# Feed-forward causal convolution: the last tap and bias move from the Vector engine to the Scalar engine, with a new pair of semaphores

A Trainium2 kernel in raw Bass, reviewed for correctness before it was run.

## The reference

~~~python
import jax, jax.numpy as jnp
from jax import lax
import numpy as np
D_MODEL = 1024
BATCH = 1
SEQ = 512
DEPTH = 2
DEC_BATCH = 8
DEC_SEQ = 8
PAST_LEN = 4096
PAGE_SIZE = 128
POOL_WINDOWS = (2, 4, 8, 16)
POOL_GROUPS = 4
POOL_GW = D_MODEL // 16
POOL_W = POOL_GROUPS * POOL_GW
POOL_KEEP = max(POOL_WINDOWS) - 1
MLA_HEADS = 8
QK_NOPE = D_MODEL // 16
QK_ROPE = D_MODEL // 32
V_HEAD = D_MODEL // 16
Q_LORA = 3 * D_MODEL // 8
KV_LORA = D_MODEL // 4
ROPE_THETA = 10000.0
MLA_SCALE = (QK_NOPE + QK_ROPE) ** -0.5
Q_BLOCK = 128
GM_CHUNK = 128
GM_GROUPS = 4
GM_GC = D_MODEL // 16
GM_W = GM_GROUPS * GM_GC
D_FF = ((8 * D_MODEL // 3 + 255) // 256) * 256
CONV_W = 3
N_GATES = 3
IN_SIZES = (POOL_W, Q_LORA, KV_LORA, QK_ROPE, GM_W, GM_W, N_GATES * D_MODEL)
IN_COLS = sum(IN_SIZES)
IN_SPLITS = tuple(int(v) for v in np.cumsum(IN_SIZES)[:-1])
ALPHA = (2.0 * DEPTH) ** 0.25
BETA = (8.0 * DEPTH) ** -0.25
RMS_EPS = 1e-6
LN_EPS = 1e-5
kernel_name = "hybrid_pool_mla_gmlp_deepnorm_step"
def rmsnorm(x, g):
    xf = x.astype(jnp.float32)
    y = xf * lax.rsqrt(jnp.mean(xf * xf, axis=-1, keepdims=True) + RMS_EPS)
    return (y * g).astype(x.dtype)
def layernorm(x, g, b):
    xf = x.astype(jnp.float32)
    mu = jnp.mean(xf, axis=-1, keepdims=True)
    xc = xf - mu
    var = jnp.mean(xc * xc, axis=-1, keepdims=True)
    return (xc * lax.rsqrt(var + LN_EPS) * g + b).astype(x.dtype)
def rope(x, pos):
    half = x.shape[-1] // 2
    inv = ROPE_THETA ** (-jnp.arange(half, dtype=jnp.float32) / half)
    ang = pos.astype(jnp.float32)[:, None] * inv[None, :]
    cos = jnp.cos(ang)[:, None, :]
    sin = jnp.sin(ang)[:, None, :]
    x1 = x[..., :half].astype(jnp.float32)
    x2 = x[..., half:].astype(jnp.float32)
    return jnp.concatenate([x1 * cos - x2 * sin, x1 * sin + x2 * cos], axis=-1).astype(x.dtype)
def pool_mix(z_pre, z, pos, pool_w, pool_scale):
    B, T, _ = z.shape
    P = z_pre.shape[1]
    ext = jnp.concatenate([z_pre.astype(z.dtype), z], axis=1)
    ef = ext.astype(jnp.float32)
    c = jnp.pad(jnp.cumsum(ef, axis=1), ((0, 0), (1, 0), (0, 0)))
    means = []
    for gi, w in enumerate(POOL_WINDOWS):
        sl = slice(gi * POOL_GW, (gi + 1) * POOL_GW)
        s = c[:, P + 1:P + 1 + T, sl] - c[:, P + 1 - w:P + 1 - w + T, sl]
        cnt = jnp.minimum(pos + 1, w).astype(jnp.float32)[None, :, None]
        means.append(s / cnt)
    d = (jnp.concatenate(means, axis=-1) - ef[:, P:]).astype(z.dtype)
    d = d.reshape(B, T, POOL_GROUPS, POOL_GW)
    y = jnp.einsum("btgc,gcd->btgd", d, pool_w).reshape(B, T, POOL_W) * pool_scale
    return y, ext[:, -POOL_KEEP:]
def mla_attend(q_lat, q_pe, q_pos, ckv, kpe, k_pos):
    s = (jnp.einsum("bqhc,bkc->bhqk", q_lat, ckv, preferred_element_type=jnp.float32)
         + jnp.einsum("bqhr,bkr->bhqk", q_pe, kpe, preferred_element_type=jnp.float32)) * MLA_SCALE
    s = jnp.where(k_pos[None, None, None, :] <= q_pos[None, None, :, None], s, -jnp.inf)
    p = jax.nn.softmax(s, axis=-1).astype(ckv.dtype)
    return jnp.einsum("bhqk,bkc->bqhc", p, ckv)
def prompt_attend(q_lat, q_pe, ckv, kpe, pos):
    B, S = q_lat.shape[0], q_lat.shape[1]
    nb = S // Q_BLOCK
    qlb = q_lat.reshape(B, nb, Q_BLOCK, MLA_HEADS, KV_LORA).swapaxes(0, 1)
    qpb = q_pe.reshape(B, nb, Q_BLOCK, MLA_HEADS, QK_ROPE).swapaxes(0, 1)
    posb = pos.reshape(nb, Q_BLOCK)
    def blk(args):
        ql, qp, qpos = args
        return mla_attend(ql, qp, qpos, ckv, kpe, pos)
    o = lax.map(blk, (qlb, qpb, posb))
    return o.swapaxes(0, 1).reshape(B, S, MLA_HEADS, KV_LORA)
def sample_attend(q_lat, q_pe, ckv, kpe, q_pos, ckv_past, kpe_past):
    keys_c = jnp.concatenate([ckv_past.astype(ckv.dtype), ckv], axis=1)
    keys_r = jnp.concatenate([kpe_past.astype(kpe.dtype), kpe], axis=1)
    k_pos = jnp.arange(keys_c.shape[1], dtype=jnp.int32)
    return mla_attend(q_lat, q_pe, q_pos, keys_c, keys_r, k_pos)
def gmlp_mix(u, v, v_g, v_b, w_s, b_s):
    B, T, _ = u.shape
    vn = layernorm(v, v_g, v_b)
    L = min(T, GM_CHUNK)
    nc = T // L
    ws = jnp.tril(w_s[:, :L, :L])
    vc = vn.reshape(B, nc, L, GM_GROUPS, GM_GC)
    s = jnp.einsum("gts,bnsgc->bntgc", ws, vc) + b_s[:, :L].T[None, None, :, :, None]
    return u * s.reshape(B, T, GM_W), vn
def token_mixer(h, pos, pool_pre, attend, lw):
    B, T, _ = h.shape
    z = h @ lw["w_in"]
    a_in, cq, ckv, kr, u, v, g = jnp.split(z, IN_SPLITS, axis=-1)
    ya, pool_tail = pool_mix(pool_pre, a_in, pos, lw["pool_w"], lw["pool_scale"])
    ya = ya @ lw["w_pool_out"]
    cq = rmsnorm(cq, lw["q_norm_g"])
    q = (cq @ lw["w_uq"]).reshape(B, T, MLA_HEADS, QK_NOPE + QK_ROPE)
    q_pe = rope(q[..., QK_NOPE:], pos)
    q_lat = jnp.einsum("bthn,chn->bthc", q[..., :QK_NOPE], lw["w_uk"])
    ckv = rmsnorm(ckv, lw["kv_norm_g"])
    kpe = rope(kr[:, :, None, :], pos)[:, :, 0, :]
    o_lat = attend(q_lat, q_pe, ckv, kpe)
    yb = jnp.einsum("bthc,chv->bthv", o_lat, lw["w_uv"]).reshape(B, T, MLA_HEADS * V_HEAD)
    yb = yb @ lw["w_mla_out"]
    yc, v_rows = gmlp_mix(u, v, lw["v_norm_g"], lw["v_norm_b"], lw["w_spatial"], lw["b_spatial"])
    yc = yc @ lw["w_gmlp_out"]
    gates = jax.nn.sigmoid(g.reshape(B, T, N_GATES, D_MODEL).astype(jnp.float32)).astype(h.dtype)
    m = gates[:, :, 0] * ya + gates[:, :, 1] * yb + gates[:, :, 2] * yc
    return m @ lw["w_out"], (ckv, kpe, pool_tail, v_rows)
def conv_ffn(h, prefix, w_up, conv_w, conv_b, w_down):
    a = h @ w_up
    T = a.shape[1]
    ext = jnp.concatenate([prefix.astype(a.dtype), a], axis=1)
    c = conv_b + conv_w[0] * ext[:, 0:T]
    for k in range(1, CONV_W):
        c = c + conv_w[k] * ext[:, k:k + T]
    gate, up = jnp.split(c, 2, axis=-1)
    y = (jax.nn.silu(gate) * up) @ w_down
    return y, ext[:, -(CONV_W - 1):]
def setup_inputs(seed: int = 0) -> dict:
    key = jax.random.key(seed)
    ks = iter(jax.random.split(key, 40))
    f32 = jnp.float32
    n_pages = PAST_LEN // PAGE_SIZE
    n_used = DEC_BATCH * n_pages
    n_pool = n_used + n_used // 4
    def nrm(shape, scale):
        return jax.random.normal(next(ks), shape, f32) * scale
    def gain(shape):
        return 1.0 + 0.1 * jax.random.normal(next(ks), shape, f32)
    x_prompt = nrm((BATCH, SEQ, D_MODEL), 1.0)
    x_sample = nrm((DEC_BATCH, DEC_SEQ, D_MODEL), 1.0)
    cache_ckv = nrm((DEPTH, n_pool, PAGE_SIZE, KV_LORA), 1.0)
    cache_kpe = nrm((DEPTH, n_pool, PAGE_SIZE, QK_ROPE), 1.0)
    state_pool = nrm((DEPTH, DEC_BATCH, POOL_KEEP, POOL_W), 1.0)
    state_ffn = nrm((DEPTH, DEC_BATCH, CONV_W - 1, 2 * D_FF), 1.0)
    perm = jax.random.permutation(next(ks), n_pool)
    page_table = perm[:n_used].reshape(DEC_BATCH, n_pages).astype(jnp.int32)
    return {
        "x_prompt": x_prompt,
        "x_sample": x_sample,
        "cache_ckv": cache_ckv,
        "cache_kpe": cache_kpe,
        "state_pool": state_pool,
        "state_ffn": state_ffn,
        "page_table": page_table,
        "w_in": nrm((DEPTH, D_MODEL, IN_COLS), D_MODEL ** -0.5),
        "pool_w": nrm((DEPTH, POOL_GROUPS, POOL_GW, POOL_GW), POOL_GW ** -0.5),
        "pool_scale": gain((DEPTH, POOL_W)),
        "w_pool_out": nrm((DEPTH, POOL_W, D_MODEL), POOL_W ** -0.5),
        "q_norm_g": gain((DEPTH, Q_LORA)),
        "w_uq": nrm((DEPTH, Q_LORA, MLA_HEADS * (QK_NOPE + QK_ROPE)), Q_LORA ** -0.5),
        "kv_norm_g": gain((DEPTH, KV_LORA)),
        "w_uk": nrm((DEPTH, KV_LORA, MLA_HEADS, QK_NOPE), KV_LORA ** -0.5),
        "w_uv": nrm((DEPTH, KV_LORA, MLA_HEADS, V_HEAD), KV_LORA ** -0.5),
        "w_mla_out": nrm((DEPTH, MLA_HEADS * V_HEAD, D_MODEL), (MLA_HEADS * V_HEAD) ** -0.5),
        "v_norm_g": gain((DEPTH, GM_W)),
        "v_norm_b": nrm((DEPTH, GM_W), 0.02),
        "w_spatial": nrm((DEPTH, GM_GROUPS, GM_CHUNK, GM_CHUNK), GM_CHUNK ** -0.5),
        "b_spatial": gain((DEPTH, GM_GROUPS, GM_CHUNK)),
        "w_gmlp_out": nrm((DEPTH, GM_W, D_MODEL), GM_W ** -0.5),
        "w_out": nrm((DEPTH, D_MODEL, D_MODEL), BETA * D_MODEL ** -0.5),
        "ln1_g": gain((DEPTH, D_MODEL)),
        "ln1_b": nrm((DEPTH, D_MODEL), 0.02),
        "w_up": nrm((DEPTH, D_MODEL, 2 * D_FF), D_MODEL ** -0.5),
        "conv_w": nrm((DEPTH, CONV_W, 2 * D_FF), CONV_W ** -0.5),
        "conv_b": nrm((DEPTH, 2 * D_FF), 0.02),
        "w_down": nrm((DEPTH, D_FF, D_MODEL), BETA * D_FF ** -0.5),
        "ln2_g": gain((DEPTH, D_MODEL)),
        "ln2_b": nrm((DEPTH, D_MODEL), 0.02),
    }
def reference(x_prompt, x_sample, cache_ckv, cache_kpe, state_pool, state_ffn, page_table,
              w_in, pool_w, pool_scale, w_pool_out, q_norm_g, w_uq, kv_norm_g, w_uk, w_uv,
              w_mla_out, v_norm_g, v_norm_b, w_spatial, b_spatial, w_gmlp_out, w_out,
              ln1_g, ln1_b, w_up, conv_w, conv_b, w_down, ln2_g, ln2_b):
    B, S, _ = x_prompt.shape
    DB, T, _ = x_sample.shape
    ps = cache_ckv.shape[2]
    n_pages = page_table.shape[1]
    past = n_pages * ps
    pos_p = jnp.arange(S, dtype=jnp.int32)
    pos_s = past + jnp.arange(T, dtype=jnp.int32)
    xp, xs = x_prompt, x_sample
    ckv_p_l, kpe_p_l, ckv_s_l, kpe_s_l = [], [], [], []
    pool_p_l, pool_s_l, ffn_p_l, ffn_s_l, gv_s_l = [], [], [], [], []
    for l in range(DEPTH):
        lw = {"w_in": w_in[l], "pool_w": pool_w[l], "pool_scale": pool_scale[l],
              "w_pool_out": w_pool_out[l], "q_norm_g": q_norm_g[l], "w_uq": w_uq[l],
              "kv_norm_g": kv_norm_g[l], "w_uk": w_uk[l], "w_uv": w_uv[l],
              "w_mla_out": w_mla_out[l], "v_norm_g": v_norm_g[l], "v_norm_b": v_norm_b[l],
              "w_spatial": w_spatial[l], "b_spatial": b_spatial[l],
              "w_gmlp_out": w_gmlp_out[l], "w_out": w_out[l]}
        mix_p, (ckv_p, kpe_p, tail_p, _) = token_mixer(
            xp, pos_p, jnp.zeros((B, POOL_KEEP, POOL_W), xp.dtype),
            lambda ql, qp, c, k: prompt_attend(ql, qp, c, k, pos_p), lw)
        xp = layernorm(ALPHA * xp + mix_p, ln1_g[l], ln1_b[l])
        ffn_p, conv_tail_p = conv_ffn(xp, jnp.zeros((B, CONV_W - 1, 2 * D_FF), xp.dtype),
                                      w_up[l], conv_w[l], conv_b[l], w_down[l])
        xp = layernorm(ALPHA * xp + ffn_p, ln2_g[l], ln2_b[l])
        ckv_past = cache_ckv[l, page_table].reshape(DB, past, KV_LORA)
        kpe_past = cache_kpe[l, page_table].reshape(DB, past, QK_ROPE)
        mix_s, (ckv_s, kpe_s, tail_s, v_s) = token_mixer(
            xs, pos_s, state_pool[l],
            lambda ql, qp, c, k: sample_attend(ql, qp, c, k, pos_s, ckv_past, kpe_past), lw)
        xs = layernorm(ALPHA * xs + mix_s, ln1_g[l], ln1_b[l])
        ffn_s, conv_tail_s = conv_ffn(xs, state_ffn[l], w_up[l], conv_w[l], conv_b[l], w_down[l])
        xs = layernorm(ALPHA * xs + ffn_s, ln2_g[l], ln2_b[l])
        ckv_p_l.append(ckv_p)
        kpe_p_l.append(kpe_p)
        ckv_s_l.append(ckv_s)
        kpe_s_l.append(kpe_s)
        pool_p_l.append(tail_p)
        pool_s_l.append(tail_s)
        ffn_p_l.append(conv_tail_p)
        ffn_s_l.append(conv_tail_s)
        gv_s_l.append(v_s)
    n_new_pages = (B * S) // ps
    new_ckv_prompt = jnp.stack(ckv_p_l).reshape(DEPTH, n_new_pages, ps, KV_LORA)
    new_kpe_prompt = jnp.stack(kpe_p_l).reshape(DEPTH, n_new_pages, ps, QK_ROPE)
    new_ckv_sample = jnp.stack(ckv_s_l)
    new_kpe_sample = jnp.stack(kpe_s_l)
    new_pool_prompt = jnp.stack(pool_p_l)
    new_pool_sample = jnp.stack(pool_s_l)
    new_ffn_prompt = jnp.stack(ffn_p_l)
    new_ffn_sample = jnp.stack(ffn_s_l)
    new_gmlp_v_sample = jnp.stack(gv_s_l)
    return (xp, xs, new_ckv_prompt, new_kpe_prompt, new_ckv_sample, new_kpe_sample,
            new_pool_prompt, new_pool_sample, new_ffn_prompt, new_ffn_sample, new_gmlp_v_sample)
_drawn_inputs = setup_inputs
def setup_inputs(seed=0):
    import zlib
    import numpy as np
    out = dict(_drawn_inputs(seed))
    spreads = {}
    factors = {'cache_ckv': 8.0, 'cache_kpe': 8.0, 'q_norm_g': 8.0, 'v_norm_b': 3.007, 'conv_b': 6.681}
    for name, (base, spread) in spreads.items():
        noise = np.random.default_rng([zlib.crc32(name.encode()), seed]).standard_normal(out[name].shape)
        drawn = base * np.exp(spread * noise) if base else spread * noise
        out[name] = __import__('jax').numpy.asarray(drawn.astype(out[name].dtype))
    for name, factor in factors.items():
        out[name] = (out[name] * factor).astype(out[name].dtype)
    return out
~~~

## The kernel before

This version passed the check below.

Parts that the change does not touch are left out, as marked.

~~~python
from contextlib import ExitStack
import concourse.bass as bass
from concourse import mybir
F32 = mybir.dt.float32
F32R = mybir.dt.float32r
I32 = mybir.dt.int32
ALU = mybir.AluOpType
ACT = mybir.ActivationFunctionType
AX = mybir.AxisListType
P = 128
D = 1024
DT = D // P
SEQ = 512
DB, DS = 8, 8
NS = DB * DS
T = SEQ + NS
HT = T // 2
DEPTH = 2
PAGES = 32
WINDOWS = (2, 4, 8, 16)
KEEP = max(WINDOWS) - 1
HEADS, NOPE, ROPE, VH = 8, 64, 32, 64
QL, KL = 384, 256
QT, KT = QL // P, KL // P
FF = 2816
FT = FF // P
FH = FT // 2
SCALE = float((NOPE + ROPE) ** -0.5)
ALPHA = float((2.0 * DEPTH) ** 0.25)
RMS_EPS, LN_EPS = 1e-6, 1e-5
NEG = -1.0e30
# ... lines 32 to 34 left out
EXTP = KEEP + SEQ
EXTS = KEEP + DS
EXT = EXTP + DB * EXTS
CVP, CVS = 2 + SEQ, 2 + DS
CV = CVP + DB * CVS
GP = 2
NG = PAGES // GP
NQ = 4
NU2 = DB * NG // NQ
HP = P // 2
ROPE_AT = (0, 2, 1, 3)
ROW = 2 * KL + HP
KEYS_AT = ROW
FROW = ROW + 4 * P
W_IN, W_UQ, W_MIX, W_OUT, W_FFN = 0, 12, 14, 46, 54
W_HALF = 2 * FH + DT
NW = W_FFN + 2 * W_HALF
UW = FH * P
WSTEP = 128
IN_FIRST = (0, 1, 2, 3, 4, 10)
UP_FIRST = (0, 2, 4)
U_INA, U_IN, U_UQ, U_MIX, U_OUT, U_UPA = 0, 6, 18, 20, 52, 68
U_FFN, U_DOWN = (74, 104), (96, 126)
NU = 142
M_INA, M_IN, M_UQ, M_MIX, M_OUT, M_UPA = 0, 3, 9, 12, 36, 44
M_FFN, M_DOWN = (47, 62), (58, 73)
NM = 81
# ... lines 62 to 76 left out
RAW_OF = [_slots(u)[0] for u in range(NU)] * DEPTH
SPLIT_OF = [_slots(u)[1] for u in range(NU)] * DEPTH
LANDING = [RAW_OF[:u + 1].count(RAW_OF[u]) for u in range(DEPTH * NU)]
RAW_BEFORE = [max([v for v in range(u) if RAW_OF[v] == RAW_OF[u]], default=None) for u in range(DEPTH * NU)]
C_PS, C_QG, C_KG, C_VG, C_VB, C_1G, C_1B, C_2G, C_2B = 0, 2, 5, 7, 9, 11, 19, 27, 35
C_CW, C_CB = 43, 43 + 3 * 2 * FT
NPAR = C_CB + 2 * FT
N_STORES = 7
B_SP, B_WS, B_PW, B_BS, B_BD = 0, 2 * DB * KEEP, 2 * DB * KEEP + 512, 2 * DB * KEEP + 768, 2 * DB * KEEP + 1024
BRANCH_W = B_BD + 4 * NS
N_MEET = 1
CONST_COLS = [("ident", 128), ("rot", 128), ("cos", T), ("sin", T), ("triu", 128), ("cmask", 128),
              ("two_i", 64), ("bmask", 64), ("ones", 128), ("sel", 512), ("swap", 128),
              ("ramp", 32), ("invw", 2), ("maskn", 256), ("pmod", 1), ("rmask", 3)]
CONST_W = sum(n for _, n in CONST_COLS)
def build(nc, x_t, x_save, cache_wide, page_table, branch_in, w_uk, w_ukt, w_uv, state_ffn_t, params,
# ... lines 93 to 95 left out
    with ctx:
        TB = T * 4
# ... lines 98 to 116 left out
        X = at("X", [P, DT, T], F32, r_x)
        XS2 = at("XS2", [P, DT, 2, T], F32R, r_xs)
        XH, XL = XS2[:, :, 0, :], XS2[:, :, 1, :]
        LSQ = at("LS2", [P, DT, 2, T], F32, r_xs)[:, :, 1, :]
        Z = at("Z", [P, 10, T], F32, r_z)
        CQH = at("CQH", [P, QT, T], F32R, r_xs)
        CQL = at("CQL", [P, QT, T], F32R, r_xs + 3 * TB)
        QR = at("QR", [P, 2, T], F32, r_xs + 6 * TB)
        ROT = at("ROT", [P, 3, T], F32, r_xs + 8 * TB)
        QNH = at("QNH", [P, 4, T], F32R, r_m)
        QNL = at("QNL", [P, 4, T], F32R, r_m + 4 * TB)
        QPE = at("QPE", [P, 2, T], F32, r_m + 8 * TB)
        KPF = at("KPF", [P, T], F32, r_m + 10 * TB)
        o = r_m + 11 * TB
        QS = at("QS", [P, 4, NS], F32, o); o += 4 * NS * 4
        CKS = at("CKS", [P, KT, NS], F32, o); o += KT * NS * 4
        VN = at("VN", [NS, KL], F32, o); o += KL * 4
        CKH = at("CKH", [P, KT, T], F32R, o); o += KT * TB
        CKL = at("CKL", [P, KT, T], F32R, o); o += KT * TB
        QSPZ1 = at("QSPZ1", [P, 512], F32, o); o += 2048
        assert o <= r_m + 17 * TB
        OAC = at("OAC", [P, DB, KL], F32, r_m + 17 * TB)
        o = r_m
        SQ = at("SQ", [P, 3, T], F32, o); o += 3 * TB
        T2 = at("T2", [P, 2, EXT], F32, o); o += 2 * EXT * 4
        RS = at("RS", [P, 3, T], F32, o); o += 3 * TB
        VT = at("VT", [P, 5, 256], F32, o); o += 5120
        WST = at("WST", [P, 4, P], F32, o); o += 2048
        BDW = at("BDW", [NS, 4, NS], F32, o); o += 1024
        T1 = at("T1", [P, 2, EXT], F32, o); o += 2 * EXT * 4
        EX = at("EX", [P, 2, EXT], F32, o); o += 2 * EXT * 4
        o = max(o, r_m + 17 * TB)
        BRI = at("BRI", [P, BRANCH_W], F32, o); o += BRANCH_W * 4
        assert o <= r_m + 2 * FH * TB
        SQV = at("SQV", [P, 2, T], F32, o); o += 2 * TB
        assert o <= r_m + 2 * FH * TB
        DD = at("DD", [P, 2, T], F32, r_t)
        YA = at("YA", [P, 2, T], F32, r_y)
        YC = at("YC", [P, 2, T], F32, r_y + 2 * TB)
        YL = at("YL", [P, 4, T], F32R, r_y)
        OLS = at("OLS", [P, KT, 512], F32, r_m)
        WUK2 = at("WUK2", [P, KT, 512], F32, r_q)
        WUKT = at("WUKT", [P, 4, KL], F32, r_q + 4096)
        KNH = at("KNH", [P, 4, SEQ], F32R, r_q)
        QSF = at("QSF", [P, KT, 512], F32, r_q + 8192)
        QSPZ0 = at("QSPZ0", [P, 512], F32, r_q + 12288)
        WUV = at("WUV", [P, KT, 512], F32, r_q + 14336)
        QSP = (QSPZ0, QSPZ1)
        RAW = [at(f"RAW{n}", [P, NQ, FROW], F32, o) for n, o in
# ... lines 166 to 168 left out
        KNL = at("KNL", [P, 4, SEQ], F32R, o); o += 8192
        PP = at("PP", [P, 2, SEQ], F32, o); o += 4096
        QSR = at("QSR", [P, KT, 512], F32, o); o += 4096
# ... lines 172 to 174 left out
        PT = at("PT", [P, 4, P], F32, o); o += 2048
        assert o <= r_z + 11 * TB
        DG = at("DG", [P, DB, NS], F32, r_t)
        PRB = at("PRB", [P, 512], F32, r_t)
        o = r_t + 2048
        NMX = at("NMX", [P, DB, 5], F32, o); o += DB * 5 * 4
        SU = at("SU", [P, DB, 4], F32, o); o += DB * 16
        AL = at("AL", [P, DB, 4], F32, o); o += DB * 16
        LR = at("LR", [P, DB], F32, o); o += DB * 4
        MXI = at("MXI", [P, 4], F32, o); o += 16
        SUI = at("SUI", [P, 4], F32, o); o += 16
        CMB = at("CMB", [P, 2, DB], F32, o); o += 2 * DB * 4
        CDF = at("CDF", [P, 2, DB], F32, o); o += 2 * DB * 4
        CEX = at("CEX", [P, 2, DB], F32, o); o += 2 * DB * 4
        CWT = at("CWT", [P, 2, DB], F32, o); o += 2 * DB * 4
        VT8 = at("VT8", [P, 4, 512], F32, r_m + 11 * TB + (4 + KT) * NS * 4 + KL * 4)
        WUKH = at("WUKH", [P, KT, 512], F32R, r_z)
        WUKL = at("WUKL", [P, KT, 512], F32R, r_z + 6 * TB)
        WUVL = at("WUVL", [P, KT, 512], F32R, r_z + 4096)
        WUVH = at("WUVH", [P, KT, 512], F32R, r_z + 8 * TB)
        MAX = at("MAX", [P, 2, 16, 2], F32, r_t + 4096)
        SUM = at("SUM", [P, 2, 16, 2], F32, r_t + 4096 + 256)
        YBH = at("YBH", [P, 4, T], F32R, r_z)
        YBL = at("YBL", [P, 4, T], F32R, r_z + 4 * TB)
        SIG = at("SIG", [P, 3, T], F32, r_z + 8 * TB)
        YH = at("YH", [P, 4, T], F32R, r_q)
        MX = at("MX", [P, T], F32, r_q + 4 * TB)
        MT = at("MT", [P, T], F32, r_q + 5 * TB)
        MH = at("MH", [P, DT, T], F32R, r_m)
        ML = at("ML", [P, DT, T], F32R, r_m + DT * TB)
        XS = at("XS", [P, T], F32, r_q)
        RN = at("RN", [P, T], F32, r_q + TB)
        SS = at("SS", [P, T], F32, r_q + 2 * TB)
        SFT = at("SFT", [P, 2 * FT, 16], F32, r_z + 22528)
        o = r_z
        EB = at("EB", [P, 2, CV], F32, o); o += 2 * CV * 4
        CC = at("CC", [P, 2, CV], F32, o); o += 2 * CV * 4
        SL = at("SL", [P, CV], F32, o); o += CV * 4
        HX = at("HX", [P, T], F32, o); o += TB
        STASH = at("STASH", [P, 6, HT], F32, o); o += 6 * HT * 4
        assert o <= r_z + 22528
        TAIL = at("TAIL", [P, 2 * FH, 18], F32, r_t)
        HH = at("HH", [P, FH, T], F32R, r_m)
        HL = at("HL", [P, FH, T], F32R, r_m + FH * TB)
        WS = [at(f"WS{n}", [P, UW if n in (0, 1, 5, 6) else D], F32, o) for n, o in
              enumerate((r_w, r_w + 3 * UW * 4, r_m + 16 * TB, r_m + 16 * TB + D * 4, r_t, r_q + 3 * TB, r_q + 3 * TB + UW * 4))]
        WH = [at(f"WH{n}", [P, D if n in (2, 3) else UW], F32R, o) for n, o in
              enumerate((r_w + UW * 4, r_w + 4 * UW * 4, r_y, r_q + 8192, r_z, r_z + 2 * UW * 4,
                         r_xs, r_xs + 2 * UW * 4))]
        WL = [at(f"WL{n}", [P, D if n in (2, 3) else UW], F32R, o) for n, o in
              enumerate((r_w + 2 * UW * 4, r_w + 5 * UW * 4, r_y + D * 4, r_q + 8192 + D * 4,
                         r_z + UW * 4, r_z + 3 * UW * 4, r_xs + UW * 4, r_xs + 3 * UW * 4))]
        CST = at("CST", [P, CONST_W], F32, r_c)
        PARS = at("PARS", [P, DEPTH * NPAR], F32, r_p)
        IDXS = at("IDXS", [P, 2, DB * NG], I32, r_i)
        PTB = at("PTB", [P, DB * PAGES], I32, r_z + 3 * TB)
        PTF = at("PTF", [P, 2, DB * NG], F32, r_z + 3 * TB + 1024)
        SPL = BRI[:, B_SP:B_WS].rearrange("p (i n) -> p i n", i=2)
        WSN = BRI[:, B_WS:B_PW].rearrange("p (g t) -> p g t", g=4)
        PWB = BRI[:, B_PW:B_BS].rearrange("p (i d) -> p i d", i=2)
        BDI = BRI[0:NS, B_BD:BRANCH_W].rearrange("p (g t) -> p g t", g=4)
        BSP = BRI[:, B_BS:B_BD].rearrange("p (i t) -> p i t", i=2)
# ... lines 237 to 242 left out
        KPZ = (KPF, KPZ1)
        PS = ctx.enter_context(nc.psum_tensor("PS", [P, 8, 512], F32))
        CREDIT = {
            "mm_done0": 1, "mm_done1": 1, "mm_free0": 1, "mm_free1": 1,
            "pv_mm": 3, "o_acc": 1,
            "e_free0": 1, "e_free1": 1,
        }
        S = {}
        for names in (
                "w_landed0 w_landed1 w_landed2 w_landed3 w_landed4 w_landed5 w_landed6 w_hi w_lo",
                "mm_done0 mm_done1 mm_free0 mm_free1",
                "met_pe met_act met_dve past",
                "consts params table x_in0 x_in1 x_in2 x_in3 x_in_b x_hi x_saved y_stored "
                "stored",
                "n_xs n_sum n_xc n_sq n_sqs n_ss n_var n_std n_xn n_x n_hi n_lo",
                "br_in z_ev v_sum v_centred v_sq v_ss v_var v_std v_scaled v_norm v_turned vt",
                "q_sq q_ss q_var q_std kv_sq kv_ss kv_var kv_std q_lat kv_lat",
                "mask dd ya_mm ya tl sp_mm yc_bias yc",
                "wuk_in wuv_in cq_hi cq_lo ck_hi kr_rot rot_read kpe qn_hi qr rq_mm rq_ev qpe vn_mm "
                "qs_mm qs_even qs_odd qsp_mm",
                "g_landed0 g_landed1 g_landed2 g_landed3 qs_turned",
                "in_mm in_max in_exp in_turned in_pt in_pv in_set s_mm s_max s_exp p_turned "
                "pt_ev pv_mm o_acc cmb sw_mm cdf cex dg ol_mm ols",
                "wuk2_in pre_hi pre_lo kn_mm kn_hi kn_lo v_mm v_even v_odd",
                "a_s_mm a_max a_exp a_scaled a_turned a_pt0 a_pt1 a_pv yb_hi yb_lo",
                "xr_hi xr_lo y_hi y_lo m_sum m_hi m_lo",
                "sf_in e_prefix0 e_prefix1 e_free0 e_free1 c_ready silu h_ready h_hi h_lo",
        ):
            for name in names.split():
                S[name] = ctx.enter_context(nc.semaphore("s_" + name))
        def past(e):
            e.sem_inc(S["past"], 1)
        def raw_of(u):
            return RAW[u % 4]
        def score_bank(u):
            return 2 * (u % 2)
        def score_banks(u):
            return PS[:, score_bank(u):score_bank(u) + 2, 0:256]
        def landings(l, u):
            return (l * NU2 + u) // 4 + 1
        def prompt_unit(u):
            qt = 3 - u % 4
            return u // 4, qt, slice(qt * P, (qt + 1) * P)
        def meet(e, mine, l, k):
            e.drain().then_inc(S[mine], 1)
# ... lines 288 to 292 left out
        def param(l, c):
            return PARS[:, l * NPAR + c:l * NPAR + c + 1]
        def ln(n, half, k=DT):
            return (2 * n + half) * DT + k
        def h2(ap):
            return ap.rearrange("p (h t) -> p h t", h=2)
        def tile(tensor, i):
            return tensor[:, bass.ds(i, 1), :].rearrange("p o t -> p (o t)")
        def pair(par, rows=slice(0, P)):
            return PS[rows, 2 * par:2 * par + 2, 0:HT]
# ... lines 303 to 310 left out
        def _(sp):
# ... lines 312 to 318 left out
            def units(l, u0, unit, n, width):
                with sp.Fori(0, n // 2) as i:
                    for par in range(2):
                        sp.wait_ge(S["w_lo"], l * NU + u0 + 2 * i + par - 1)
                        past(sp)
                        sp.dma_start(WS[par][:, 0:width],
                                     w_units[bass.ds(l * NW + unit + 2 * i + par, 1), :, 0:width]
                                     .rearrange("u p c -> (u p) c")).then_inc(S[f"w_landed{par}"], WSTEP)
            fetch(0, U_INA, W_IN + IN_FIRST[0], D)
# ... lines 328 to 378 left out
        def _(pool):
            for name, n in CREDIT.items():
                pool.sem_inc(S[name], n)
            def norm(l, n, m0):
                def sum_up(half, k):
                    u = 8 * half + k
                    pool.wait_ge(S[f"mm_free{u % 2}"], CREDIT[f"mm_free{u % 2}"] + l * NM + m0 + u // 2 + 1)
                    if k == 0:
                        return
# ... lines 388 to 422 left out
            for l in range(DEPTH):
                for u in range(NU2):
# ... lines 425 to 430 left out
                    if u == 1:
                        pool.wait_ge(S["mm_done0"], CREDIT["mm_done0"] + l * NM + M_UQ + 2)
                        pool.wait_ge(S["w_lo"], l * NU + U_UQ + 2)
                    if u == 2:
# ... lines 435 to 451 left out
        def _(act):
# ... lines 453 to 465 left out
            act.dma_start(PTB[:, :], page_table.rearrange("b n -> (b n)").partition_broadcast(P))\
                .then_inc(S["table"], 16)
            act.dma_start(PARS[:, :], params.rearrange("p l n -> p (l n)")).then_inc(S["params"], 16)
            weight_hi(U_INA + 3)
            def squares(n, half, ks):
# ... lines 471 to 478 left out
            def normal_hi(n, half, ks):
                h, b0 = half_of(half), (C_1B, C_2B)[n % 2]
                for k in ks:
# ... lines 482 to 486 left out
                    if n == 2 * DEPTH - 1:
                        nc.scalar.activation(X[:, k, h], X[:, k, h], ACT.Identity,
                                             bias=param(n // 2, b0 + k)).then_inc(S["n_x"], 1)
                    else:
                        nc.scalar.activation(XH[:, k, h], X[:, k, h], ACT.Identity,
                                             bias=param(n // 2, b0 + k)).then_inc(S["n_hi"], 1)
            def half_passes(l, n, u0, m0, width):
                for u in range(16):
                    act.wait_ge(S[f"mm_done{u % 2}"], CREDIT[f"mm_done{u % 2}"] + l * NM + m0 + u // 2 + 1)
                    nxt = l * NU + u0 + u + 4
                    if nxt < DEPTH * NU:
                        if u == 15:
                            act.wait_ge(S["w_lo"], l * NU + u0 + 16)
                        if n % 2 == 1 and u == 2:
                            act.wait_ge(S["h_lo"], (l + 1) * 2 * FH)
                        weight_hi(nxt, width if u < 12 else D)
                    if u == 7:
# ... lines 504 to 513 left out
            def first_halves(l, n, u0, m0, u1, evict):
                def done(a):
                    act.wait_ge(S[f"mm_done{a % 2}"], CREDIT[f"mm_done{a % 2}"] + l * NM + m0 + a // 2 + 1)
                if n >= 0:
                    squares(n, 1, (0, 1, 2, 3))
# ... lines 519 to 542 left out
            for l in range(DEPTH):
# ... lines 544 to 562 left out
                for m in range(12):
                    act.wait_ge(S[f"mm_done{m % 2}"], CREDIT[f"mm_done{m % 2}"] + l * NM + M_IN + m // 2 + 1)
                    if m == 1:
                        act.dma_start(WUV[:, :, :], w_uv[bass.ds(l, 1)].rearrange("o (k p) h v -> p (o k) (h v)", p=P))\
# ... lines 567 to 626 left out
                def query_tile(n, par, count):
                    act.wait_ge(S[f"mm_done{par}"], CREDIT[f"mm_done{par}"] + l * NM + M_UQ + count)
                    copy(QS[:, n, :], PS[:, 2 * par + 1, HT - NS:HT])
                    copy(h2(QNH[:, n, :]), pair(par)).then_inc(S["qn_hi"], 1)
                def rope_tile(u, par, count):
                    act.wait_ge(S[f"mm_done{par}"], CREDIT[f"mm_done{par}"] + l * NM + M_UQ + count)
                    copy(h2(QR[:, u, :]), pair(par)).then_inc(S["qr"], 1)
                    act.wait_ge(S["qr"], l * 2 + u + 1)
# ... lines 635 to 694 left out
                def exponentials(u):
# ... lines 696 to 701 left out
                    nc.scalar.activation(AL[:, b, j:j + 1], NMX[:, b, j:j + 1], ACT.Exp,
                                         bias=NMX[:, b, j + 1:j + 2], scale=-1.0).then_inc(S["s_exp"], 1)
                def prompt_exponentials(v):
                    n = prompt_unit(v)[2].stop
# ... lines 706 to 756 left out
                def mix_tile(i, first=False):
                    for g in range(3):
                        act.wait_ge(S[f"mm_done{g % 2}"], CREDIT[f"mm_done{g % 2}"] + l * NM + M_MIX + 3 * i + g // 2 + 1)
                        nc.scalar.activation(h2(SIG[:, g, :]), pair(g % 2), ACT.Sigmoid)\
                            .then_inc(S[f"mm_free{g % 2}"], 1)
                        if first and g == 2:
                            sample_rows()
# ... lines 764 to 767 left out
                        if first and g == 1:
                            sample_outputs()
                    act.wait_ge(S["mm_done1"], CREDIT["mm_done1"] + l * NM + M_MIX + 3 * i + 3)
                    weight_hi_in_loop(1, LANDING[l * NU + U_MIX + 5] + 2 * i)
                    act.wait_ge(S["m_sum"], l * DT + i + 1)
# ... lines 773 to 776 left out
                for par in range(2):
                    act.wait_ge(S[f"mm_done{par}"], CREDIT[f"mm_done{par}"] + l * NM + M_OUT)
                weight_hi(l * NU + U_OUT + 2)
                act.wait_ge(S["m_lo"], (l + 1) * DT)
                past(act)
                act.dma_start(SFT[:, :, :], state_ffn_t[bass.ds(l, 1)].rearrange("o p n c -> p (o n) c"))\
                    .then_inc(S["sf_in"], 16)
                weight_hi(l * NU + U_OUT + 3)
                half_passes(l, 2 * l, U_OUT, M_OUT, D)
                def stash(a):
                    copy(STASH[:, a, :], PS[:, 2 * (a % 2), 512 - HT:512]).then_inc(S[f"mm_free{a % 2}"], 1)
                first_halves(l, 2 * l, U_UPA, M_UPA, U_FFN[0], stash)
                act.wait_ge(S["w_lo"], l * NU + U_FFN[0])
                act.wait_ge(S["sf_in"], (l + 1) * 16)
                nc.scalar.preload_act_table(ACT.Silu)
                def up_tile(hf, j, width, halved=None, last=False):
                    n0 = (l * 2 + hf) * FH + j
                    u0 = l * NU + U_FFN[hf] + 2
                    for par in range(2):
                        act.wait_ge(S[f"mm_done{par}"], CREDIT[f"mm_done{par}"] + l * NM + M_FFN[hf] + j + 1)
                        if last and par == 1:
                            weight_hi_in_loop(par, LANDING[u0 + par] + j, width)
                        act.wait_ge(S[f"e_free{par}"], CREDIT[f"e_free{par}"] + n0)
                        pre = seqs(EB[:, par, CVP:CV], CVS)
                        copy(pre[:, :, 0:2], SFT[:, bass.ds(par * FT + hf * FH + j, 1), :]
                             .rearrange("p o (b w) -> p (o b) w", b=DB)).then_inc(S[f"e_prefix{par}"], 1)
                        if halved is None:
                            copy(EB[:, par, 2:CVP], packed(par)[:, 0:SEQ])
                        else:
                            copy(EB[:, par, 2:2 + HT], STASH[:, 2 * halved + par, :])
                            copy(EB[:, par, 2 + HT:CVP], packed(par)[:, HT:SEQ])
                        copy(pre[:, :, 2:CVS], packed(par)[:, SEQ:T].rearrange("p (b t) -> p b t", b=DB))\
                            .then_inc(S[f"mm_free{par}"], 1)
                        if not last or par == 0:
                            weight_hi_in_loop(par, LANDING[u0 + par] + j, width)
                        if par == 0:
                            act.wait_ge(S["c_ready"], n0 + 1)
                            nc.scalar.activation(SL[:, 0:CV - 2], CC[:, 0, 0:CV - 2], ACT.Silu)\
                                .then_inc(S["silu"], 1)
                    if last:
                        weight_hi(l * NU + U_DOWN[1] + 2, UW)
                    act.wait_ge(S["h_ready"], n0 + 1)
                    copy(HH[:, j, :] if isinstance(j, int) else tile(HH, j), HX[:, :]).then_inc(S["h_hi"], 1)
                for hf in range(2):
                    first = 2 * len(UP_FIRST) if hf == 0 else 0
                    for j in range(first):
                        up_tile(hf, j, D, UP_FIRST.index(j) if j in UP_FIRST else None)
                    with act.Fori(first, FH - 1) as j:
                        up_tile(hf, j, D)
                    up_tile(hf, FH - 1, UW, last=hf == 1)
                    act.dma_start(o_tail[l, hf], TAIL[:, :, :]).then_inc(S["stored"], 16)
                    if hf == 0:
                        for m in range(DT):
                            u = l * NU + U_DOWN[hf] + m + 2
                            act.wait_ge(S[f"mm_done{m % 2}"], CREDIT[f"mm_done{m % 2}"] + l * NM + M_DOWN[hf] + m // 2 + 1)
                            weight_hi(u, UW if m < DT - 2 else D)
                    else:
# ... lines 834 to 842 left out
        def _(pe):
# ... lines 844 to 861 left out
            def tile_of(l, u, slot, m, par, kts, xh, xl, w=None, parts=None, before=0, at0=0, only=(0, 1), among=None):
                pe.wait_ge(S["w_lo"], l * NU + u + 1)
                pe.wait_ge(S[f"mm_free{par}"], CREDIT[f"mm_free{par}"] + l * NM + m)
                w = w or weights_of(slot)
                def out(half):
# ... lines 867 to 879 left out
            def feature_sum(n, half, l, m0):
# ... lines 881 to 883 left out
                if half == 1:
                    pe.wait_ge(S["mm_free1"], CREDIT["mm_free1"] + l * NM + m0 + 8)
                    mm = pe.matmul(PS[:, 4 + half, 0:HT], C["ones"], X[:, DT - 1, h], start=False, stop=True)
                mm.then_inc(S["n_sum"], 1)
# ... lines 888 to 902 left out
            def half_passes(l, n, u0, m0, kts, xh, xl, parts, before):
                for u in range(2):
                    pe.wait_ge(S["w_lo"], l * NU + u0 + u + 1)
                    pe.wait_ge(S[f"mm_free{u}"], CREDIT[f"mm_free{u}"] + l * NM + m0)
                    halves(range(kts - 1), (0,), weights_of(SPLIT_OF[u0 + u]), xh, xl, lambda half: PS[:, 2 * u, 0:HT], kts - 1,
                           (lambda k: pe.wait_ge(S[parts], before + k + 1)) if u == 0 else None)
# ... lines 909 to 921 left out
            for l in range(DEPTH):
# ... lines 923 to 1014 left out
                pe.wait_ge(S["pre_lo"], 2 * l + 1)
                pe.wait_ge(S["mm_free0"], CREDIT["mm_free0"] + l * NM + M_MIX)
                prompt_keys(0)
                prompt_keys(1)
# ... lines 1019 to 1029 left out
                turn_rope(1)
                pe.wait_ge(S["mm_free1"], CREDIT["mm_free1"] + l * NM + M_MIX)
                for ct in range(KT):
                    mm = pe.transpose(PS[0:NS, 2, ct * P:(ct + 1) * P], Z[:, 3 + ct, SEQ:T], ident)
# ... lines 1034 to 1225 left out
        def _(dve):
# ... lines 1227 to 1235 left out
            def centre(n, half, ks):
                h = half_of(half)
                for k in ks:
                    dve.wait_ge(S["n_sum"], 2 * n + half + 1)
                    dve.scalar_tensor_tensor(out=X[:, k, h], in0=PS[:, 4 + half, 0:HT], scalar=-1.0 / D,
                                             in1=X[:, k, h], op0=ALU.mult, op1=ALU.add).then_inc(S["n_xc"], 1)
            def variance(n, half):
                dve.wait_ge(S["n_ss"], 2 * n + half + 1)
# ... lines 1244 to 1255 left out
            def normal_lo(n, half, k):
# ... lines 1257 to 1263 left out
                dve.scalar_tensor_tensor(out=XL[:, k, h], in0=X[:, k, h], scalar=param(n // 2, (C_1B, C_2B)[n % 2] + k),
                                         in1=XH[:, k, h].bitcast(F32), op0=ALU.add, op1=ALU.subtract).then_inc(S["n_lo"], 1)
            def half_passes(l, n, u0, m0, width, residual):
                for u in range(16):
                    par, half, k = u % 2, u // 8, u % 8
                    dve.wait_ge(S[f"mm_done{par}"], CREDIT[f"mm_done{par}"] + l * NM + m0 + u // 2 + 1)
                    x = X[:, k, half_of(half)]
                    dve.scalar_tensor_tensor(out=x, in0=x, scalar=residual, in1=PS[:, 2 * par + half, 0:HT],
                                             op0=ALU.mult, op1=ALU.add).then_inc(S[f"mm_free{par}"], 1)
                    if u == 11:
                        inverse_root(n, 0)
# ... lines 1275 to 1344 left out
            for l in range(DEPTH):
# ... lines 1346 to 1358 left out
                def pool_tile(i, par):
                    dve.tensor_copy(EX[:, i, KEEP:KEEP + HT], PS[:, 2 * par, 0:HT])
                    dve.tensor_copy(EX[:, i, KEEP + HT:EXTP], PS[:, 2 * par + 1, 0:SEQ - HT])
                    dve.tensor_copy(seqs(EX[:, i, EXTP:EXT], EXTS)[:, :, KEEP:EXTS],
                                    PS[:, 2 * par + 1, SEQ - HT:HT].rearrange("p (b t) -> p b t", b=DB))\
                        .then_inc(S[f"mm_free{par}"], 1)
                def mean_square(k, bank, n, eps, sem):
                    dve.tensor_scalar(h2(RS[:, k, :]), pair(bank), 1.0 / n, eps, ALU.mult, ALU.add).then_inc(S[sem], 1)
                def inverse(k):
                    dve.reciprocal(RS[:, k, :], RS[:, k, :])
# ... lines 1369 to 1381 left out
                for m in range(11):
# ... lines 1383 to 1395 left out
                    if m == 5:
                        dve.wait_ge(S["mm_done1"], CREDIT["mm_done1"] + l * NM + M_IN + 3)
                        pool_tile(0, 1)
                        dve.wait_ge(S["q_ss"], l + 1)
# ... lines 1400 to 1405 left out
                    if m == 6:
                        dve.wait_ge(S["mm_done0"], CREDIT["mm_done0"] + l * NM + M_IN + 4)
                        pool_tile(1, 0)
                        dve.wait_ge(S["q_std"], l + 1)
# ... lines 1410 to 1462 left out
                def query_lo(n, par):
                    dve.wait_ge(S["qn_hi"], l * 4 + n + 1)
                    lo(h2(QNL[:, n, :]), pair(par), h2(QNH[:, n, :])).then_inc(S[f"mm_free{par}"], 1)
                def rope_query(u):
                    dve.wait_ge(S["rq_mm"], l * 2 + u + 1)
                    dve.tensor_tensor(h2(ROT[:, u, :]), pair(3), h2(C["sin"]), ALU.mult).then_inc(S["rq_ev"], 1)
                    dve.tensor_tensor(QPE[:, u, :], QR[:, u, :], C["cos"], ALU.mult)
                    dve.drain()
                    dve.tensor_tensor(QPE[:, u, :], QPE[:, u, :], ROT[:, u, :], ALU.add).then_inc(S["qpe"], 1)
                query_lo(0, 0)
                dve.wait_ge(S["kr_rot"], l + 1)
                dve.tensor_tensor(h2(ROT[:, 2, :]), pair(2), h2(C["sin"]), ALU.mult).then_inc(S["rot_read"], 1)
                dve.tensor_tensor(Z[:, 5, :], Z[:, 5, :], C["cos"], ALU.mult)
                dve.drain()
                dve.tensor_tensor(Z[:, 5, :], Z[:, 5, :], ROT[:, 2, :], ALU.add).then_inc(S["kpe"], 1)
                query_lo(1, 1)
                dve.wait_ge(S["z_ev"], (l + 1) * 16)
# ... lines 1480 to 1541 left out
                def accumulate(u):
# ... lines 1543 to 1549 left out
                    dve.scalar_tensor_tensor(out=OAC[:, b, :], in0=OAC[:, b, :], scalar=al, in1=PS[:, 7, 0:KL],
                                             op0=ALU.mult, op1=ALU.add).then_inc(S["o_acc"], 1)
                def maxima(v):
                    n = prompt_unit(v)[2].stop
# ... lines 1554 to 1559 left out
                    dve.tensor_scalar(MAX[:, 1, v, :], MAX[:, 0, v, :], -SCALE, None, ALU.mult)\
                        .then_inc(S["a_max"], 1)
                def scale(v):
                    n = prompt_unit(v)[2].stop
                    for e in range(2):
# ... lines 1565 to 1640 left out
                def mix_tile(i, first=False):
                    m = l * NM + M_MIX + 3 * i
                    u = l * NU + U_MIX + 4 * i
                    weight_lo_in_loop(u + 2, 0)
# ... lines 1645 to 1659 left out
                    dve.drain()
                    dve.tensor_tensor(MX[:, :], MX[:, :], MT[:, :], ALU.add)
                    dve.drain()
                    dve.wait_ge(S["mm_done1"], CREDIT["mm_done1"] + m + 3)
                    dve.tensor_tensor(h2(MT[:, :]), pair(1), h2(SIG[:, 2, :]), ALU.mult)\
                        .then_inc(S["mm_free1"], 1)
                    weight_lo_in_loop(u + 5, 1)
                    dve.drain()
                    dve.tensor_tensor(MX[:, :], MX[:, :], MT[:, :], ALU.add).then_inc(S["m_sum"], 1)
                    dve.wait_ge(S["m_hi"], l * DT + i + 1)
                    lo(tile(ML, i), MX[:, :], tile(MH, i)).then_inc(S["m_lo"], 1)
                mix_tile(0, first=True)
                with dve.Fori(1, DT) as i:
                    mix_tile(i)
                for u in (2, 3):
                    weight_lo(l * NU + U_OUT + u)
                half_passes(l, 2 * l, U_OUT, M_OUT, D, ALPHA)
                first_halves(l, 2 * l, U_UPA, U_FFN[0])
                for par in range(2):
                    dve.memset(EB[:, par, 0:2], 0.0)
                def up_tile(hf, j, width, halved=False, last=False):
                    n0 = (l * 2 + hf) * FH + j
                    u0 = l * NU + U_FFN[hf] + 2 * j
                    for par in range(2):
                        if last and par == 1:
                            weight_lo_in_loop(u0 + 3, 1, width)
                        dve.wait_ge(S[f"e_prefix{par}"], n0 + 1)
                        dve.wait_ge(S[f"mm_free{par}"], CREDIT[f"mm_free{par}"] + l * NM + M_FFN[hf] + j + 1)
                        c = par * FT + hf * FH + j
                        e, cc = EB[:, par, :], CC[:, par, 0:CV - 2]
                        def tap(k):
                            return PARS[:, bass.ds(l * NPAR + C_CW + k * 2 * FT + c, 1)]
                        dve.tensor_scalar(cc, e[:, 2:CV], tap(2), PARS[:, bass.ds(l * NPAR + C_CB + c, 1)],
                                          ALU.mult, ALU.add)
                        dve.tensor_copy(TAIL[:, bass.ds(par * FH + j, 1), 0:2]
                                        .rearrange("p o k -> p (o k)"), e[:, SEQ:CVP])
                        dve.drain()
                        if halved:
                            weight_lo_in_loop(u0 + 2 + par, par, width)
                        dve.scalar_tensor_tensor(out=cc, in0=e[:, 1:CV - 1], scalar=tap(1), in1=cc,
                                                 op0=ALU.mult, op1=ALU.add)
                        dve.tensor_copy(TAIL[:, bass.ds(par * FH + j, 1), 2:18]
                                        .rearrange("p o (b k) -> p (o b) k", b=DB),
                                        seqs(e[:, CVP:CV], CVS)[:, :, DS:CVS])
                        dve.drain()
                        dve.scalar_tensor_tensor(out=cc, in0=e[:, 0:CV - 2], scalar=tap(0), in1=cc,
                                                 op0=ALU.mult, op1=ALU.add).then_inc(S[f"e_free{par}"], 1)
                        if par == 0:
                            dve.drain().then_inc(S["c_ready"], 1)
                            if not halved:
                                weight_lo_in_loop(u0 + 2, 0, width)
                    dve.drain()
                    dve.wait_ge(S["silu"], n0 + 1)
                    dve.tensor_tensor(HX[:, 0:SEQ], SL[:, 0:SEQ], CC[:, 1, 0:SEQ], ALU.mult)
                    dve.tensor_tensor(HX[:, SEQ:T].rearrange("p (b t) -> p b t", b=DB),
                                      seqs(SL[:, CVP:CV], CVS)[:, :, 0:DS],
                                      seqs(CC[:, 1, CVP:CV], CVS)[:, :, 0:DS], ALU.mult)\
                        .then_inc(S["h_ready"], 1)
                    if not halved and not last:
                        weight_lo_in_loop(u0 + 3, 1, width)
                    dve.wait_ge(S["h_hi"], n0 + 1)
                    at = HL[:, j, :] if isinstance(j, int) else tile(HL, j)
                    lo(at, HX[:, :], HH[:, j, :] if isinstance(j, int) else tile(HH, j)).then_inc(S["h_lo"], 1)
                for hf in range(2):
                    if hf == 1:
# ... lines 1725 to 1732 left out
                    if hf == 0:
                        dve.wait_ge(S["n_x"], ln(2 * l, 1))
                        for m in range(DT):
                            par = m % 2
                            dve.wait_ge(S[f"mm_done{par}"], CREDIT[f"mm_done{par}"] + l * NM + M_DOWN[0] + m // 2 + 1)
                            x = X[:, m, :]
                            dve.scalar_tensor_tensor(out=h2(x), in0=h2(x), scalar=ALPHA, in1=pair(par),
                                                     op0=ALU.mult, op1=ALU.add).then_inc(S[f"mm_free{par}"], 1)
                            weight_lo(l * NU + U_DOWN[0] + m + 2, UW if m < DT - 2 else D)
                        dve.drain()
# ... lines 1743 to 1788 left out
def _weight_units(w):
# ... lines 1790 to 1795 left out
    for l in range(DEPTH):
        w_in = w["w_in"][l]
        starts = [UV0 + 256, UV0 + 384, 256, 384, 512, 0, P, 256 + QL, 256 + QL + P, None, UV0, UV0 + P]
        for m, c0 in enumerate(starts):
            put(l, W_IN + m, np.tile(w_in[:, KR0:KR0 + ROPE], (1, 4)) if c0 is None else w_in[:, c0:c0 + P])
# ... lines 1801 to 1823 left out
def _branch_inputs(w):
    import numpy as np
    out = np.zeros((DEPTH, P, BRANCH_W), np.float32)
    for l in range(DEPTH):
        out[l, :, B_SP:B_WS] = _per_feature(w["state_pool"][l].reshape(DB * KEEP, 256)).reshape(P, -1)
        out[l, :, B_WS:B_PW] = w["w_spatial"][l].transpose(2, 0, 1).reshape(P, -1)
        for g in range(4):
# ... lines 1831 to 1834 left out
            out[l, 0:NS, B_BD + g * NS:B_BD + (g + 1) * NS] = np.tile(w["w_spatial"][l, g, 0:DS, 0:DS].T, (DB, DB))
# ... lines 1836 to 1857 left out
_INS = ["x_t", "cache_wide", "page_table", "branch_in", "w_uk", "w_ukt", "w_uv", "state_ffn_t",
        "params", "w_units", "consts"]
_OUTS = {"y": (P, DT, T), "ckv": (DEPTH, P, KT, T), "kpe": (DEPTH, ROPE, T), "pool_p": (DEPTH, P, 2, KEEP),
         "pool_s": (DEPTH, P, 2, DB * KEEP), "tail": (DEPTH, 2, P, 2 * FH, 18), "gv": (DEPTH, DB, DS, 256)}
def kernel(**inputs):
# ... lines 1863 to 1877 left out
    for name in _INS:
        a = np.ascontiguousarray(laid[name] if name in laid else w[name])
        arrays[f"in_{name}"] = a
        args.append(nc.dram_tensor(f"in_{name}", a.shape, mybir.dt.from_np(a.dtype), kind="ExternalInput").ap())
    for name, shape in _OUTS.items():
        args.append(nc.dram_tensor(f"out_{name}", shape, F32, kind="ExternalOutput").ap())
    args.insert(1, nc.dram_tensor("x_save", (P, DT, T), F32, kind="Internal").ap())
# ... lines 1885 to 1888 left out
~~~

## The change

The three-tap convolution in the feed-forward up tiles is a chain of Vector-engine passes over each 592-column row, and this version takes the first pass off that chain. The Scalar engine, which has just filled `EB`, starts the accumulator `CC` with one Identity activation, using tap 2 as its per-partition scale and the convolution bias as its bias. It then signals `c_begun0` or `c_begun1`. The Vector engine saves the prompt tail meanwhile, waits for that signal and adds taps 1 and 0 as before.

~~~diff
--- before.py
+++ after.py
@@ -265,9 +265,9 @@
                 "pt_ev pv_mm o_acc cmb sw_mm cdf cex dg ol_mm ols",
                 "wuk2_in pre_hi pre_lo kn_mm kn_hi kn_lo v_mm v_even v_odd",
                 "a_s_mm a_max a_exp a_scaled a_turned a_pt0 a_pt1 a_pv yb_hi yb_lo",
                 "xr_hi xr_lo y_hi y_lo m_sum m_hi m_lo",
-                "sf_in e_prefix0 e_prefix1 e_free0 e_free1 c_ready silu h_ready h_hi h_lo",
+                "sf_in e_prefix0 e_prefix1 e_free0 e_free1 c_begun0 c_begun1 c_ready silu h_ready h_hi h_lo",
         ):
             for name in names.split():
                 S[name] = ctx.enter_context(nc.semaphore("s_" + name))
         def past(e):
@@ -806,8 +806,13 @@
                             copy(EB[:, par, 2:2 + HT], STASH[:, 2 * halved + par, :])
                             copy(EB[:, par, 2 + HT:CVP], packed(par)[:, HT:SEQ])
                         copy(pre[:, :, 2:CVS], packed(par)[:, SEQ:T].rearrange("p (b t) -> p b t", b=DB))\
                             .then_inc(S[f"mm_free{par}"], 1)
+                        c = par * FT + hf * FH + j
+                        act.wait_ge(S[f"mm_free{par}"], CREDIT[f"mm_free{par}"] + l * NM + M_FFN[hf] + j + 1)
+                        nc.scalar.activation(CC[:, par, 0:CV - 2], EB[:, par, 2:CV], ACT.Identity,
+                                             scale=PARS[:, bass.ds(l * NPAR + C_CW + 4 * FT + c, 1)],
+                                             bias=PARS[:, bass.ds(l * NPAR + C_CB + c, 1)]).then_inc(S[f"c_begun{par}"], 1)
                         if not last or par == 0:
                             weight_hi_in_loop(par, LANDING[u0 + par] + j, width)
                         if par == 0:
                             act.wait_ge(S["c_ready"], n0 + 1)
@@ -1676,8 +1681,9 @@
                 half_passes(l, 2 * l, U_OUT, M_OUT, D, ALPHA)
                 first_halves(l, 2 * l, U_UPA, U_FFN[0])
                 for par in range(2):
                     dve.memset(EB[:, par, 0:2], 0.0)
+                dve.drain()
                 def up_tile(hf, j, width, halved=False, last=False):
                     n0 = (l * 2 + hf) * FH + j
                     u0 = l * NU + U_FFN[hf] + 2 * j
                     for par in range(2):
@@ -1688,15 +1694,13 @@
                         c = par * FT + hf * FH + j
                         e, cc = EB[:, par, :], CC[:, par, 0:CV - 2]
                         def tap(k):
                             return PARS[:, bass.ds(l * NPAR + C_CW + k * 2 * FT + c, 1)]
-                        dve.tensor_scalar(cc, e[:, 2:CV], tap(2), PARS[:, bass.ds(l * NPAR + C_CB + c, 1)],
-                                          ALU.mult, ALU.add)
                         dve.tensor_copy(TAIL[:, bass.ds(par * FH + j, 1), 0:2]
                                         .rearrange("p o k -> p (o k)"), e[:, SEQ:CVP])
-                        dve.drain()
                         if halved:
                             weight_lo_in_loop(u0 + 2 + par, par, width)
+                        dve.wait_ge(S[f"c_begun{par}"], n0 + 1)
                         dve.scalar_tensor_tensor(out=cc, in0=e[:, 1:CV - 1], scalar=tap(1), in1=cc,
                                                  op0=ALU.mult, op1=ALU.add)
                         dve.tensor_copy(TAIL[:, bass.ds(par * FH + j, 1), 2:18]
                                         .rearrange("p o (b k) -> p (o b) k", b=DB),
~~~

## The check

The check is the build for the chip, then a run in the instruction-level simulator with its race detector on. The run must end, and the outputs must be finite and agree with the reference within bounds. The ways it can end:

A. it passes
B. a data race: two accesses to the same memory (SBUF, PSUM or DRAM) that nothing orders, a PSUM bank conflict among them
C. a semaphore race: a wait that different increments can meet, or an increment or clear that is not ordered with a wait and can change what the wait sees
D. deadlock or hang: instructions wait on each other for ever, whether the build finds the cycle, the simulator stops, or the run times out
E. NaN or inf turns up in an output or on the way
F. wrong values: finite, but they differ from the reference by more than the check allows
G. a read of memory that was never written or still holds another tile's data, or an access out of bounds
H. the build refuses the kernel: no space, an operand or instruction that the hardware rules do not allow, or a check of the builder such as low-precision accumulation
I. the chip stops the program with an error

## The review, before the run

**`CC` reused across trips (highest risk).** `CC[:, par]` now has a first writer on ACT, while DVE updates it and reads it last in `HX = SL * CC[:, 1]`. ACT could overwrite `CC` for trip j+1 while DVE still reads trip j.
- Every ACT `up_tile` ends with `act.wait_ge(S["h_ready"], n0 + 1)`. `h_ready` is incremented by the second `HX` product, the last reader of `CC[:, 1]`.
- The first `HX` product carries no increment, but it is earlier on the same in-order engine. The old `HX` to `HH` copy already relied on that.
- `CC[:, 0]` is read by the Silu. DVE waits on `silu` before `h_ready`, so that read has also finished.
- The static trips, the `Fori` trips, the peeled last trip and the step from `hf` 0 to 1 all pass through this wait.

**ACT reading its own `EB` writes.** Program order alone would not be enough. The new `act.wait_ge(S[f"mm_free{par}"], ... + j + 1)` waits for the last copy into `EB`.
- Before tile j the count is `CREDIT + l*NM + M_FFN[hf] + j`. PE needs that value to start the tile, and only this copy adds the next one. DVE already waits for the same number.
- The prefix and prompt copies are earlier on ACT. Columns 2 to 593 are all written; ACT does not read columns 0:2.

**ACT to DVE hand-over.** DVE waits for `c_begun{par} >= n0 + 1` before tap 1 reads and writes `cc`.
- ACT increments once per par per tile. For `hf` 0 that is 6 static, 4 looped and 1 peeled; for `hf` 1 it is 10 and 1. Both give 11, and `n0 = (l*2+hf)*FH + j` counts the same.

**Removed drain.** It separated the old first pass from tap 1, and also the `memset` of `EB[:, par, 0:2]` from its first reader. The first use is replaced by the `c_begun` wait, the second by the new `dve.drain()` after the memsets. The tail copy writes `TAIL` columns disjoint from the later copy. The drains before tap 0 and before `HX` remain.

**`EB` release.** `e_free` still sits on tap 0, DVE's last read. ACT's own read is earlier in ACT order and precedes tap 0 through `c_begun`.

**Aliased memory.** `CC` occupies bytes 4752 to 9504 of `r_z`, over `YBH`, `YBL`, `WH4` and `WL4`.
- The first ACT write of a half follows `mm_done` of its up tile. PE is in order, so its earlier reads of those buffers are done, and the DVE writes PE waited for are ordered too.
- At the end, reuse for down weights at `u == 2` waits for all of `h_lo`, which follows every `CC` access. `STASH`, at 14184 and above, is clear.

**Deadlock.** ACT issues the activation right after its copy, with one wait that its own copy satisfies. It comes before `weight_hi_in_loop` on the ordinary path and before the `c_ready` wait. In the halved trips DVE waits for the split weight before `c_begun`; ACT supplies both without needing DVE in between. On the last tile both engines move the par 1 weight to the front. No new cycle.

**Operands and numerics.** Tap 2 is `C_CW + 4*FT + c`, equal to `tap(2)`, and the bias column matches. ACT computes `func(scale * in + bias)`, and the Trainium skill, "ScalarE: Activation LUTs", allows [128,1] pointers for both and says Identity is in every table set, so the preloaded Silu set serves. One fused rounding replaces two. All operands are fp32 in SBUF. `PARS` already feeds ACT biases earlier in the layer.

**Resources.** The list holds 151 semaphores before and 153 after.

**Least trust.** The `scale` and `bias` pointers are addressed by the ACT loop register. DVE used the same two register-addressed columns in its `tensor_scalar`, and ACT already uses dynamic slices for `SFT` and `HH`. The visible code does not show a dynamic pointer scalar on ACT.

Chances: A 0.86, B 0.05, C 0.01, D 0.02, E 0.01, F 0.02, G 0.01, H 0.02, I 0.00.

Forecast: A

## The result

The version passed the check. It also gave the right result on a Trainium2 chip.

## An earlier try

An earlier version of this change failed with a data race:

~~~text
RaceCondition: Single-core race (core 0)
READ(m_EB_129) without proper synchronization with prior op WRITE(m_EB_129) which is DVE instruction #572, but this READ is only synchronized with DVE instructions through #570.
Prior Instruction I-16248 : DVE Memset out=[dt.float32@m_EB_129_set:[[1188, 128], [1, 2]]] mode=Const constant=0 
Current Instruction I-16256 : DVE TensorScalarPtr wait:S[s_c_begun0]>=1 out=[dt.float32@m_CC_130_set:[[1188, 128], [1, 592]]] in=[dt.float32@m_EB_129_set+1:[[1188, 128], [1, 592]], dt.float32@m_PARS_161_set+87:[[438, 128], [1, 1]], dt.float32@m_CC_130_set:[[1188, 128], [1, 592]]] op0=AluOpType.mult reverse0=False op1=AluOpType.add reverse1=False apply_transpose=False is_tensor_scalar_addr=False is_scalar_tensor_tensor=True is_tensor_tensor_scan=False negate_second_output=False 
~~~

From that version to this one:

~~~diff
--- before.py
+++ after.py
@@ -1676,18 +1676,19 @@
                 mix_tile(0, first=True)
                 with dve.Fori(1, DT) as i:
                     mix_tile(i)
                 for u in (2, 3):
                     weight_lo(l * NU + U_OUT + u)
                 half_passes(l, 2 * l, U_OUT, M_OUT, D, ALPHA)
                 first_halves(l, 2 * l, U_UPA, U_FFN[0])
                 for par in range(2):
                     dve.memset(EB[:, par, 0:2], 0.0)
+                dve.drain()
                 def up_tile(hf, j, width, halved=False, last=False):
                     n0 = (l * 2 + hf) * FH + j
                     u0 = l * NU + U_FFN[hf] + 2 * j
                     for par in range(2):
                         if last and par == 1:
                             weight_lo_in_loop(u0 + 3, 1, width)
                         dve.wait_ge(S[f"e_prefix{par}"], n0 + 1)
                         dve.wait_ge(S[f"mm_free{par}"], CREDIT[f"mm_free{par}"] + l * NM + M_FFN[hf] + j + 1)
                         c = par * FT + hf * FH + j
~~~

## Which parts matter

Each of these was run through the same check:

- the change without its part at lines 810 to 810 (from `if not last or par == 0:`) of the kernel before: deadlocked ("DeadlockException: Deadlock detected! / simulate(): machine quiescent with 8 timeline(s) still parked — deadlock: /   core 0 I-1401: parked on SemWait { wait: SyncWait { sync_type: semaphore, id: 111, ant_name: Some("s_mm_free0"), wait_mode: sem_ge_imm, wait_value: Some(75), wait_reg: None }, receive_overhead_ns: 8 }")
- the change without its part at lines 1680 to 1680 (from `def up_tile(hf, j, width, halved=False, last=False):`) of the kernel before: failed with a data race ("RaceCondition: Single-core race (core 0) / READ(m_EB_129) without proper synchronization with prior op WRITE(m_EB_129) which is DVE instruction #572, but this READ is only synchronized with DVE instructions through #570. / Prior Instruction I-16248 : DVE Memset out=[dt.float32@m_EB_129_set:[[1188, 128], [1, 2]]] mode=Const constant=0 ")
- the change without its part at lines 1692 to 1699 (from `dve.tensor_scalar(cc, e[:, 2:CV], tap(2), PARS[:, bass.ds(l * NPAR + C`) of the kernel before: failed with a data race ("RaceCondition: Single-core race (core 0) / WRITE(m_CC_130) without proper synchronization with prior op WRITE(m_CC_130) which is DVE instruction #574, but this WRITE is only synchronized with DVE instructions through #570. / Prior Instruction I-16253 : DVE TensorScalarPtr wait:S[s_mm_free0]>=49 out=[dt.float32@m_CC_130_set:[[1188, 128], [1, 592]]] in=[dt.float32@m_EB_129_set+2:[[1188, 128], [1, 592]], dt.float32@m_PARS_161_set+131:[[438, 128], [1, 1]], dt.float32@m_PARS_161_set+175:[[438, 128], [1, 1]]] op0=AluOpType.mult reverse0=False op1=AluOpType.add")

## Why

The version passed the simulated check and gave the right result on a chip. Four places carry the risk. Runs decide three of them; the fourth rests on the code and the pass.

**The zero columns of `EB`.** `dve.memset(EB[:, par, 0:2], 0.0)` fills two columns that the ACT pass never reads, since it takes `EB[:, par, 2:CV]`. Tap 1 reads `e[:, 1:CV - 1]`, so it needs column 1. The drain that this change removed inside `up_tile` used to stand between the memset and tap 1.

`c_begun0` cannot replace that drain, because before the first tile's signal ACT waits on nothing that follows the memset. The earlier try had the `c_begun` wait but no drain after the memsets, and it failed. The report names the memset as `DVE instruction #572` and the reader as synchronized only `through #570`.

The reader waits for `S[s_c_begun0]>=1` and reads `m_PARS_161_set+87`, which is `C_CW + 2*FT` = 43 + 44 for layer 0 and c = 0. That is tap 1 of the first tile. Leaving out only the new drain gives the same report. Par 1's memset is also covered by the drain that still stands before par 0's tap 0.

**One first writer of `CC`.** With the old `tensor_scalar` and its drain kept, and the `c_begun` wait left out, the run fails with a write-write race on `m_CC_130`. The prior instruction waits for `s_mm_free0` at 49 = 1 + 47 + 0 + 1, which is layer 0, `hf` 0, j = 0. The other writer is not printed. The ACT activation fits, since both engines wait for that same `mm_free0` value and then nothing orders them.

In the final code DVE adds to `cc` only after `dve.wait_ge(S[f"c_begun{par}"], n0 + 1)`. ACT increments once per par per tile, 11 per half, as `n0` counts.

**The hand-over must be signalled.** In DVE order the `c_begun0` wait comes first, then the taps, then `dve.drain().then_inc(S["c_ready"], 1)`. In ACT order the activation comes before the `c_ready` wait. Without the activation, nobody increments `c_begun0`. DVE stays at its wait, and ACT waits for a `c_ready` that lies behind it.

The simulator reported a deadlock. The one printed waiter wants `s_mm_free0` at 75, far past the first tile. That would equal Pool's `sum_up` wait at u = 0 with `m0` = `M_DOWN[1]` = 73 (the call lies in lines left out), so it looks like a bystander. The engine is not printed.

**Reuse of `CC` and `EB` in the next trip.** ACT ends each tile with `act.wait_ge(S["h_ready"], n0 + 1)`, which follows the last read of `CC`. `EB` is freed by `e_free` on tap 0, after `c_begun` has covered ACT's own read. The `h_ready` wait also follows tap 0, so it covers `EB` in the next trip as well.

**Not settled.** No run removes only ACT's new wait on `mm_free`, which orders its copies into `EB` before its own read. A race report seems likely without it (not run). Speed is not shown either.

## On a chip

The run on a Trainium2 chip gave the right result, so what the simulator pass left open, such as the real Identity pass with its pointer scale and bias, held there. Nothing shown says whether the earlier try would have gone wrong on a chip: the Trainium skill's VectorE page reports that one intervening DVE op can remove a stale same-engine read, and that version had the second memset and a tail copy between the memset and tap 1.

## The review in hindsight

The forecast was right. The deciding step was under "Removed drain": the review saw that the old drain had two uses, separating the first pass from tap 1 and also "the `memset` of `EB[:, par, 0:2]` from its first reader". It then matched each use to its own replacement, the `c_begun` wait and the new `dve.drain()`. The earlier try and the run without the new drain both failed at exactly the second of these.

The hand-over and deadlock paragraphs also agree with the other two runs: without the increment the run deadlocked, without the wait (and with the old first pass kept) it raced, and in the final version the counts meet. The place the review trusted least, register-addressed pointer operands on ACT, caused no trouble in the build, the simulator or the chip run. That doubt was fair, since no visible line used them that way before. No real flaw stands out.

## What to carry to other kernels

Before removing a drain, list every earlier access on that engine that it separated from a later access to the same memory, one of the two a write, and not only the pair beside it. Check for each pair what orders it now, and add an order where nothing does. A semaphore incremented on another engine's compute instruction covers that engine's own earlier compute work and what it had itself waited for, so it does not cover a memset on the waiting engine unless the other engine had waited for that memset. When a pass moves to another engine, remove the old writer and add the signal and the wait together: with one side missing, the runs here ended in a race or a deadlock.
